# A change to a kernel

A Trainium2 kernel in raw Bass. Each change is traced through the code before it is run; then its result is given, and at the end why.

## The inputs

From the reference program:

~~~python
D_MODEL = 1024
BATCH = 1
SEQ = 256
DEPTH = 1
D_MIX = D_MODEL
ATTN_WIDTH = D_MIX // 2
CONV_WIDTH = D_MIX - ATTN_WIDTH
N_HEADS = 8
HEAD_DIM = ATTN_WIDTH // N_HEADS
CONV_KERNEL = 31
MOBA_BLOCK = 256
MOBA_TOPK = 3
Q_CHUNK = 64
ROPE_THETA = 10000.0
D_FF = -(-8 * D_MODEL // (3 * 256)) * 256
EPS = 1e-6
D_IN = 3 * ATTN_WIDTH + 2 * CONV_WIDTH
DEPTH_2 = 2
CHUNK = 64
Q_BLOCK = 128
N_MIXERS = 2
N_HEADS_2 = 16
HEAD_DIM_2 = 64
D_ATT = N_HEADS_2 * HEAD_DIM_2
SSM_GROUP = 16
D_SSM = D_MODEL
N_GROUPS = D_SSM // SSM_GROUP
STATE = 64
_FF_RAW = -(-8 * D_MODEL // 3)
D_FF_2 = -(-_FF_RAW // 256) * 256
N_FOX = (DEPTH_2 + 1) // 2
N_S5 = DEPTH_2 // 2
DT_MIN = 1e-3
DT_MAX = 1e-1
_drawn_inputs = setup_inputs
def setup_inputs(seed=0):
    out = dict(first_inputs(seed))
    for name, value in second_inputs(seed + 1).items():
        if name != "x":
            out[name + "_2"] = value
    return out
def setup_inputs(seed=0):
    import zlib
    import numpy as np
    out = dict(_drawn_inputs(seed))
    spreads = {}
    factors = {'norm1_g': 3.243,
     'glu_b': 3.31,
     'q_norm_g': 8.0,
     'k_norm_g': 8.0,
     'conv_ln_g': 3.288,
     'conv_ln_b': 3.356,
     'norm2_g': 2.704,
     'fox_q_gain_2': 4.9,
     'fox_k_gain_2': 4.862,
     's5_lam_re_2': 200.0,
     'mix_post_gain_2': 12.055,
     'ffn_pre_gain_2': 7.476,
     'ffn_post_gain_2': 42.208,
     's5_log_dt_2': 54.784,
     's5_lam_im_2': 50.032,
     's5_b_re_2': 64.0,
     's5_b_im_2': 64.0,
     's5_c_re_2': 64.0,
     's5_c_im_2': 64.0}
    for name, (base, spread) in spreads.items():
        noise = np.random.default_rng([zlib.crc32(name.encode()), seed]).standard_normal(out[name].shape)
        drawn = base * np.exp(spread * noise) if base else spread * noise
        out[name] = jnp.asarray(drawn.astype(out[name].dtype))
    for name, factor in factors.items():
        out[name] = (out[name] * factor).astype(out[name].dtype)
    return out
~~~

## The kernel

This version passes the check below. Parts that the changes do not touch are left out, as marked.

~~~python
import math
from contextlib import ExitStack
import numpy as np
import concourse.bass as bass
from concourse import mybir
F32 = mybir.dt.float32
F32R = mybir.dt.float32r
BF16 = mybir.dt.bfloat16
ACT = mybir.ActivationFunctionType
ALU = mybir.AluOpType
AX = mybir.AxisListType
P = 128
TOK = 256
RT = TOK // P
D = 1024
KT = D // P
# ... lines 17 to 29 left out
SC = 16
T = 8
NCH = TOK // T
GB = 4
NBLK = NG // GB
UNIT = 2048
RAW = 4
RING = 2
NEG = -3.0e38
NORMS = ("n1", "q", "k", "ln", "f1", "fp", "blk0", "blk1", "blk2", "blk3", "pm0", "f2", "pf0", "s", "pm1", "f3", "pf1")
NORM_COUNTS = {st: 1 if st in ("q", "k", "ln") or st[:3] == "blk" else RT for st in NORMS}
class Program:
# ... lines 42 to 46 left out
    KINDS = {
        "nat_ready": (("n1", "ao", "f1", "fp", "fo", "f2", "s", "f3"), 2),
        "transposed": (("n1", "ao", "f1", "fp", "fo", "f2", "s", "f3"), 8),
        "high_ready": (("n1", "ao", "f1", "fp", "fo", "f2", "s", "yg", "f3"), 8),
        "act_ready": (("n1", "ao", "f1", "fp", "fo", "f2", "s", "yg", "f3"), 8),
        "squares": (("n1", "f1", "fp", "pm0", "f2", "pf0", "s", "pm1", "f3", "pf1"), 2),
        "head_sums": (("q", "k", "ln", "blk0", "blk1", "blk2", "blk3"), 1),
        "var": (NORMS, NORM_COUNTS), "rstd": (NORMS, NORM_COUNTS),
        "first": (("o1", "f1", "o2", "f2", "o3", "f3"), 1),
        "x_ready": (("f1", "fp", "pm0", "pf0", "pm1", "pf1"), 2),
        "normed": (("pm0", "pf0", "pm1", "pf1"), 2),
        "sq": (("q", "k", "blk0", "blk1", "blk2", "blk3"), 2),
        "silu": (("f1", "f2", "f3"), FP), "prod": (("f1", "f2", "f3"), FP),
        "ghigh": (("f1", "f2", "f3"), FP), "glow": (("f1", "f2", "f3"), FP),
# ... lines 61 to 74 left out
    def sem(self, name):
        shared, _ = self.resolve(name)
        if shared not in self.sems:
            self.sems[shared] = self.ctx.enter_context(self.nc.semaphore(shared))
        return self.sems[shared]
    def past(self, name, value):
        return self.sem(name), self.resolve(name)[1] + value
    def plan_units(self):
# ... lines 83 to 113 left out
        ffn("f1", io["w_gate"][0], io["w_up"][0], io["w_down"][0])
# ... lines 115 to 119 left out
        ffn("f2", io["ffn_w_gate_2"][0], io["ffn_w_up_2"][0], io["ffn_w_down_2"][0])
# ... lines 121 to 123 left out
        ffn("f3", io["ffn_w_gate_2"][1], io["ffn_w_up_2"][1], io["ffn_w_down_2"][1])
    def place(self):
# ... lines 126 to 179 left out
        self.BB1, self.BB2 = pen("BB1", [P, NG, SC]), pen("BB2", [P, NG, SC])
        self.C12 = pen("C12", [P, 2, NG, SC])
        self.C1, self.C2 = self.C12[:, 0], self.C12[:, 1]
        self.F1, self.F2 = pen("F1", [P, NG, T + 1]), pen("F2", [P, NG, T + 1])
        self.G1, self.G2 = pen("G1", [P, NG, T]), pen("G2", [P, NG, T])
        pen = Pen(W0)
        self.rtb = pen("rtb", [P, 2, GB, T, SC])
        self.ob = pen("ob", [P, 2, GB, T + 1, SC])
        self.otmp = pen("otmp", [P, GB, T + 1, SC])
        self.rsb = pen("rsb", [P, 2, GB, P])
        self.ksb = pen("ksb", [P, 2, 2 * P])
        pen = Pen(W0)
        self.Bri = pen("Bri", [P, 2, NG, SC])
        self.btmp = pen("btmp", [P, NG, SC])
        self.AR, self.AI = pen("AR", [P, NG, T + 1]), pen("AI", [P, NG, T + 1])
# ... lines 195 to 238 left out
        self.Uall = pen("Uall", [P, 16, 4, NCH])
# ... lines 240 to 243 left out
        self.uT = self.nat[:].rearrange("p h (t j c) -> p h t j c", t=T, j=4)
        self.TTab = at("TTab", [P, NG, P], F32, R0)
        self.sgT, self.yoT = (at(n, [P, KT, TOK], F32, R0 + 8192 * i) for i, n in enumerate(("sgT", "yoT")))
        self.yoH, self.yoL = (at(n, [P, KT, TOK], F32R, R0 + 8192 * i) for i, n in ((2, "yoH"), (3, "yoL")))
        self.ygT = at("ygT", [P, KT, TOK], F32, self.where["Uall"])
        self.V = at("Vst", [P, NG, NCH], F32, self.where["actH"])
        self.W = at("Wst", [P, NG, NCH], F32, self.where["actL"])
        self.Ur = at("Ur", [P, 16, T, SC], F32, self.where["actL"])
        self.Vc = at("Vc", [P, 16, P], F32, self.where["actL"])
        self.Ysb = at("Ysb", [P, T, 16, SC], F32, self.where["CT"])
        self.ctmp1 = at("ctmp1", [P, NG, 16], F32, self.where["Uall"])
        self.ctmp2 = at("ctmp2", [P, NG, 16], F32, self.where["Uall"] + 4096)
# ... lines 256 to 258 left out
        self.Kd = dr("K_dram", [P, NBLK, 2 * P])
# ... lines 260 to 262 left out
    def load_unit(self, sp, n0, view, it=0):
        n = n0 + 4 * it
        if n0 >= RAW:
            sp.wait_ge(self.lo_done, n - RAW + 1)
        k = view.shape[1]
        dst = self.wraw[:, n0 % RAW, :].rearrange("p (k c) -> p k c", k=k)
        sp.dma_start(dst, view).then_inc(self.landed[n0 % RAW], 16)
    def split_high(self, act, n0, it=0):
# ... lines 271 to 275 left out
    def split_low(self, dve, n0, it=0):
# ... lines 277 to 280 left out
    def mm_features(self, pe, n0, bank, it=0, ready=None, order=range(KT)):
# ... lines 282 to 313 left out
    def mm_k_pair(self, pe, n0, base, xh, xl, k0, kn, waits=(), step=1, first=None):
# ... lines 315 to 342 left out
    def pe_turn(self, pe, st, banks, n=KT, scaled=True):
        def one(kt, r):
            out = self.tp_spot(kt, banks)[:, r * P:(r + 1) * P]
            cols = slice(kt * P, (kt + 1) * P)
            if scaled:
                return pe.matmul(out, self.x[:, r, cols], self.rdiag[:, r, :], start=True, stop=True)
            return pe.transpose(out, self.nat[:, r, cols], self.ident[:])
        early = len(banks) if scaled else 0
        for r in range(RT):
            pe.wait_ge(*self.past(st + "_nat_ready", r + 1))
            for kt in range(early):
                last = one(kt, r)
                if r == RT - 1:
                    last.then_inc(self.sem(st + "_transposed"), 1)
        for kt in range(early, n):
            if kt >= len(banks):
                pe.wait_ge(*self.past(st + "_act_ready", kt - len(banks) + 1))
            for r in range(RT):
                last = one(kt, r)
            last.then_inc(self.sem(st + "_transposed"), 1)
    def act_turn(self, act, st, banks, n=KT, gain=None):
        for kt in range(n):
            act.wait_ge(*self.past(st + "_transposed", kt + 1))
            g = 1.0 if gain is None else self.vec[:, gain + kt:gain + kt + 1]
            act.activation(self.actH[:, kt, :], self.tp_spot(kt, banks), ACT.Copy, scale=g)\
               .then_inc(self.sem(st + "_high_ready"), 1)
    def dve_turn(self, dve, st, banks, n=KT, gain=None):
        for kt in range(n):
            dve.wait_ge(*self.past(st + "_high_ready", kt + 1))
            hi = self.actH[:, kt, :].bitcast(F32)
            if gain is None:
                i = dve.tensor_tensor(self.actL[:, kt, :], self.tp_spot(kt, banks), hi, ALU.subtract)
            else:
                i = dve.scalar_tensor_tensor(self.actL[:, kt, :], self.tp_spot(kt, banks),
                                             self.vec[:, gain + kt:gain + kt + 1], hi, ALU.mult, ALU.subtract)
            i.then_inc(self.sem(st + "_act_ready"), 1)
    def act_squares(self, act, st, src, r, *ready):
        act.wait_ge(*ready)
        act.activation(self.nat[:, r, :], src, ACT.Square, accum_out=self.ss[:, r:r + 1])\
# ... lines 382 to 404 left out
    def dve_postnorm(self, dve, st, base, gain, gain_ready, gain_value):
        dve.wait_ge(*self.past(gain_ready, gain_value))
        g = gain[:].rearrange("p (a b) -> p a b", a=2)
# ... lines 408 to 417 left out
    def pe_pair(self, pe, st, n0, a, f0, it=0, f_step=0, ready=None):
# ... lines 419 to 425 left out
    def act_pair(self, act, st, n0, a, f0, it=0, f_step=0):
# ... lines 427 to 434 left out
        dst = self.gH[:, bass.ds(2 * f, 2), :] if f_step else self.gH[:, 2 * f:2 * f + 2, :]
        act.activation(dst, self.prod[:].rearrange("p (a b) -> p a b", a=2), ACT.Copy)\
           .then_inc(self.sem(st + "_ghigh"), 1)
    def dve_pair(self, dve, st, n0, a, f0, it=0, f_step=0):
# ... lines 439 to 452 left out
    def over_pairs(self, eng, one, prep=None):
# ... lines 454 to 456 left out
        with eng.Fori(0, (FP - 1) // 2) as it:
# ... lines 458 to 494 left out
    def pool_prep(self, pool, b0, it=0, step=0):
        b = b0 + step * it
        half = b0 // 2 + it if step else b0 // 2
        done = self.sem("prep_pool")
# ... lines 499 to 502 left out
        g = bass.ds(GB * b, GB) if step else slice(GB * b, GB * b + GB)
        def times(out, f, w, n):
            return pool.tensor_tensor(out, f[:, g, :].unsqueeze(3).to_broadcast([P, GB, n, SC]),
                                      w[:, g, :].unsqueeze(2).to_broadcast([P, GB, n, SC]), ALU.mult)
        if b0 > 0:
            pool.wait_ge(done, 6 * b)
        r, o, t = self.rtb[:, s], self.ob[:, s], self.otmp
        times(r, self.G1, self.BB1, T).then_inc(done, 1)
        times(t[:, :, 0:T, :], self.G2, self.BB2, T).then_inc(done, 1)
        pool.wait_ge(done, 6 * b + 2)
        pool.tensor_tensor(r, r, t[:, :, 0:T, :], ALU.add).then_inc(done, 1)
        times(o, self.F1, self.C1, T + 1).then_inc(done, 1)
        pool.wait_ge(done, 6 * b + 3)
        times(t[:], self.F2, self.C2, T + 1).then_inc(done, 1)
        pool.wait_ge(done, 6 * b + 5)
        pool.tensor_tensor(o, o, t[:], ALU.add).then_inc(done, 1)
    def pe_prep(self, pe, a, b0, it=0, step=0):
# ... lines 520 to 525 left out
        for i in range(GB):
# ... lines 527 to 529 left out
        for i in range(GB):
            last = pe.matmul(self.ps[32 * i:32 * i + 32, a + 3, 0:P],
                             self.rtb[:, s, i, T - 2:T, :].rearrange("p t c -> p (t c)"),
                             self.ob[:, s, i, 0:T, :].rearrange("p t c -> p (t c)"), start=True, stop=True)
        last.then_inc(self.sem("prep_kmul"), 1)
    def act_prep(self, act, a, b0, it=0, step=0):
# ... lines 536 to 540 left out
        act.activation(self.rsb[:, s], self.ps[:, a + 2, :].rearrange("p (i c) -> p i c", i=GB), ACT.Copy)\
# ... lines 542 to 546 left out
        g = bass.ds(GB * b, GB) if step else slice(GB * b, GB * b + GB)
        stored = self.sem(f"prep_stored{s}")
        act.dma_start(self.Rd[:, g, :], self.rsb[:, s]).then_inc(stored, 16)
        act.dma_start(self.Kd[:, bass.ds(b, 1) if step else slice(b, b + 1), :], self.ksb[:, s:s + 1])\
           .then_inc(stored, 16)
        act.dma_start(self.Od[:, g, :].rearrange("p g (t c) -> p g t c", c=SC),
                      self.ob[:, s, :, 1:T + 1, :]).then_inc(stored, 16)
# ... lines 554 to 621 left out
    def pe_heads(self, pe, st, src, heads, ready, value, banks, first_fill):
        pe.wait_ge(*self.past(ready, value))
        w = src.shape[-1]
        for f in range((heads[1] - heads[0]) // 2):
# ... lines 626 to 628 left out
            for i in range(2):
                for r in range(RT):
                    c = (2 * i + r) * P
                    last = pe.transpose(self.ps[0:w, banks[n % 2], c:c + P], src[:, r, heads[0] + 2 * f + i, :],
                                        self.ident[:])
            last.then_inc(self.sem(st + "_heads_in"), 1)
    def act_heads(self, act, st, dst, heads, banks, first_fill):
        w = dst.shape[0]
        for f in range((heads[1] - heads[0]) // 2):
# ... lines 638 to 640 left out
            act.activation(dst[:, h:h + 2, :], self.ps[0:w, banks[n % 2], :].rearrange("p (h t) -> p h t", h=2),
                           ACT.Copy).then_inc(self.sem(st + "_heads_out"), 1)
class Chain:
    def __init__(self, eng, sem):
        self.eng, self.sem, self.n = eng, sem, 0
# ... lines 646 to 649 left out
    def wait(self, n=None):
        self.eng.wait_ge(self.sem, self.n if n is None else n)
# ... lines 652 to 750 left out
def pool_s5_inputs(m, c, pool):
    s = m.small
    pool.wait_ge(*m.past("b_in", 16))
    z = [s[n][:].unsqueeze(2).to_broadcast([P, NG, SC]) for n in ("zr", "zi")]
# ... lines 755 to 759 left out
def pool_s5_powers(m, c, pool):
    powers(c, pool, m.AR, m.AI, (m.small["ar"][:], m.small["ai"][:]), m.atmp, m.atmp2, T + 1)
    pool.memset(m.zero1[:], 0.0).then_inc(m.sem("powers"), 1)
def s5_power_tables(m):
    up, dn = slice(0, 64), slice(64, 128)
    rev = slice(T - 1, None, -1)
    parts = []
    for out, top, sign_t, bottom, sign_b, ks in (
            (m.F1, m.AR, 1.0, m.AI, -1.0, slice(0, T + 1)), (m.F2, m.AI, -1.0, m.AR, -1.0, slice(0, T + 1)),
# ... lines 769 to 771 left out
def pool_s5_phases(m, c, pool):
# ... lines 773 to 775 left out
    while n < T:
# ... lines 777 to 779 left out
        c.step(pool.tensor_tensor(t[3], mg, mg, ALU.mult))
        c.wait()
        c.step(pool.tensor_tensor(cr, t[0], t[1], ALU.subtract))
        c.step(pool.tensor_scalar(ci, t[2], 2.0, None, ALU.mult))
        c.step(pool.tensor_copy(mg, t[3]))
        c.wait()
        n *= 2
    powers(c, pool, m.CT, m.ST, (cr, ci), m.ctmp1, m.ctmp2, NCH)
    c(pool.tensor_scalar(m.ST[64:128, :, :], m.ST[64:128, :, :], -1.0, None, ALU.mult))
    c.step(pool.memset(m.D0[:, :, 0:1], 0.0))
    c.step(pool.tensor_copy(m.D0[:, :, 1:NCH], mg.unsqueeze(2).to_broadcast([P, NG, NCH - 1])))
# ... lines 791 to 796 stand in the diff
def build(nc, io, out):
    with ExitStack() as ctx:
        m = Program(nc, ctx, io)
        sem, ps, first = m.sem, m.ps, m.first
        nmax, rsum, rinv = m.nmax, m.rsum, m.rinv
        block = ctx.enter_context(nc.Block())
        X_IN = io["x"][0]
        @block.sync
        def _(sp):
            for r in range(RT):
                sp.dma_start(m.x[:, r, :], X_IN[r * P:(r + 1) * P, :]).then_inc(sem(f"x_in{r}"), 16)
            def ffn(st, wg, wu):
                n = first[st + ".up"]
                def pair(n0, c, it):
                    for i, w in enumerate((wg, wu)):
                        v = w[:, bass.ds(c, 256)] if it is not None else w[:, c:c + 256]
                        m.load_unit(sp, n0 + i, v.rearrange("(k p) c -> p k c", p=P), 0 if it is None else it)
                pair(n, 0, None)
                with sp.Fori(0, (FP - 1) // 2) as it:
                    for j in range(2):
                        pair(n + 2 + 2 * j, 256 * (1 + j) + 512 * it, it)
                return n + 2 * FP
            n = 0
            starts = {first["f1.up"]: ("f1", io["w_gate"][0], io["w_up"][0]),
                      first["f2.up"]: ("f2", io["ffn_w_gate_2"][0], io["ffn_w_up_2"][0]),
                      first["f3.up"]: ("f3", io["ffn_w_gate_2"][1], io["ffn_w_up_2"][1])}
            while n < len(m.units):
                if n in starts:
                    n = ffn(*starts[n])
# ... lines 826 to 835 stand in the diff
                sp.wait_ge(*m.past("pf1_x_ready", r + 1))
                sp.dma_start(out[0, r * P:(r + 1) * P, :], m.x[:, r, :]).then_inc(sem("stored"), 16)
            sp.wait_ge(*m.past("stored", 16 * RT))
        @block.gpsimd
        def _(pool):
            c = pool_constants(m, pool)
            m.pool_rstd(pool, "n1", D, "n1_squares")
            pool.wait_ge(*m.past("qk_in", 16 * 2))
            for i in (0, 2):
                c(pool.tensor_scalar(m.qkg[:, i, :], m.qkg[:, i, :], HD ** -0.5, None, ALU.mult))
            for i in range(2):
# ... lines 847 to 860 left out
            def conv(k0, k1):
                acc = m.cacc[:, 2, :]
                for k in range(k0, k1):
                    w = m.taps[:, 4 * k + 2:4 * k + 3].to_broadcast([P, TOK])
                    src, out = m.hpad[:, 2, k:k + TOK], acc if k == 0 else m.ctmp[:]
                    c(pool.tensor_tensor(out, src, w, ALU.mult))
# ... lines 867 to 881 left out
            m.pool_rstd(pool, "f1", D, "f1_squares")
# ... lines 883 to 893 left out
            m.pool_rstd(pool, "fp", D, "fp_squares")
# ... lines 895 to 905 left out
            m.pool_rstd(pool, "f2", D, "f2_squares")
# ... lines 907 to 911 left out
                g = slice(16 * j, 16 * j + 16)
                pool.tensor_tensor(m.V[:, g, :], m.V[:, g, :], m.CT[:, g, :], ALU.mult).then_inc(sem("vc"), 1)
            for j in range(4):
                pool.wait_ge(*m.past("zs_done", j + 1))
                g = slice(16 * j, 16 * j + 16)
                pool.tensor_tensor(m.W[:, g, :], m.W[:, g, :], m.CT[:, g, :], ALU.mult).then_inc(sem("zc"), 1)
            m.pool_rstd(pool, "pm1", D, "pm1_squares")
            m.pool_rstd(pool, "f3", D, "f3_squares")
            m.pool_rstd(pool, "pf1", D, "pf1_squares")
        @block.tensor
        def _(pe):
# ... lines 923 to 929 stand in the diff
                if name == "v":
                    pe.wait_ge(*m.past("glu", 4))
                for h in range(2):
                    m.mm_half_k(pe, first[name] + h, banks, h)
            m.pe_heads(pe, "a1", m.qn[:].rearrange("p r (h d) -> p r h d", d=HD), (0, H1), "q_ready", 2, (2, 3), 0)
            m.pe_heads(pe, "a1", m.kn[:].rearrange("p r (h d) -> p r h d", d=HD), (0, H1), "k_ready", 2, (2, 3),
                       H1 // 2)
            pe.wait_ge(*m.past("a1_heads_out", H1))
            pe.wait_ge(*m.past("v_out", 2))
            def conv_and_norm(i):
                h, part = divmod(i, 3)
# ... lines 941 to 959 left out
                                             start=(j == 0), stop=(j == 3))
                    last.then_inc(sem("ln_second"), 1)
            m.pe_attention(pe, "a1", (0, H1), m.qt, m.kt1, m.vn, m.p1, m.pt1, (4, 5), (6, 7),
                           lambda r, h: ps[:, r, h * HD:(h + 1) * HD], conv_and_norm)
            m.pe_turn(pe, "ao", (0, 1, 2), n=4, scaled=False)
            n = first["o1"]
            ao = (("ao_act_ready", 1),)
            m.mm_k_pair(pe, n, 4, m.actH, m.actL, 0, KT, ao)
            pe.wait_ge(*m.past("ln_diag", 2))
            pe.matmul(ps[:, 3, 0:TOK], m.ones[:], m.diag[:], start=True, stop=True).then_inc(sem("ln_spread"), 1)
            m.mm_k_pair(pe, n + 1, 4, m.actH, m.actL, 2, KT, (("ao_act_ready", 3),))
# ... lines 971 to 980 stand in the diff
                for k in range(KT):
                    xh, xl = m.actH[:, k, r * P:(r + 1) * P], m.actL[:, k, r * P:(r + 1) * P]
                    o = ps[:, 0, H2 * r:H2 * r + H2]
                    pe.matmul(o, xh, m.wfH[:, k, :], start=(k == 0), stop=False)
                    pe.matmul(o, xh, m.wfL[:, k, :], start=False, stop=False)
                    last = pe.matmul(o, xl, m.wfH[:, k, :], start=False, stop=(k == KT - 1))
            last.then_inc(sem("f_done"), 1)
            n = first["fox"]
            for i, banks in enumerate(((4, 5), (6, 7), (4, 5))):
                if i == 2:
                    pe.wait_ge(*m.past("fox_out", 2))
# ... lines 992 to 1018 left out
                if i % 3 == 2:
                    return
                i = i // 3 * 2 + i % 3
                if i == 0:
                    pe.wait_ge(*m.past("half_out", 2))
                if i == 8:
                    pe.wait_ge(*m.past("fox_out", 14))
                m.mm_quarter(pe, n + 12 + i // 4, (4, 5), i // 4 % 2, i % 4)
            m.pe_attention(pe, "a2", (8, 16), m.qt2, m.kt2, m.va, m.p2, m.pt2, (0, 1), (2, 3),
                           lambda r, h: ps[:, 6 + r, (h - 8) * HD:(h - 7) * HD], others_b)
            m.pe_turn(pe, "fo", (0, 1, 2, 3), scaled=False)
            for i in range(4):
# ... lines 1031 to 1040 stand in the diff
            pe.wait_ge(*m.past("ut_d", 2))
            for h in range(2):
                for t in range(T):
                    i = T * h + t
                    last = pe.transpose(ps[:, 4 + i // 4, (i % 4) * P:(i % 4 + 1) * P],
                                        m.uT[:, h, t, :, :].rearrange("p j c -> p (j c)"), idn[:])
                    if i % 4 == 3:
                        last.then_inc(sem("u_chunked"), 1)
            for q in range(16):
                if q % 8 == 0:
                    pe.wait_ge(*m.past("ur_a", q // 8 + 1))
                    pe.wait_ge(*m.past("ur_d", q // 8 + 1))
# ... lines 1053 to 1059 left out
            for q in range(16):
                for j in range(4):
                    last = pe.matmul(ps[32 * j:32 * j + 32, 4 + q // 4, (q % 4) * P:(q % 4 + 1) * P],
                                     m.Uall[:, q, j, :], m.RTab[:, 16 * j + q, :], start=True, stop=True)
# ... lines 1064 to 1066 left out
                if q % 4 == 0:
                    pe.wait_ge(*m.past("vc_a" if q % 8 == 0 else "vc_d", q // 8 + 1))
                last = pe.transpose(ps[:, q // 4, (q % 4) * P:(q % 4 + 1) * P], m.Vc[:, q, :], idn[:])
                if q % 4 == 3:
                    last.then_inc(sem("v_turned"), 1)
            def swap(j, src, bank, ready, value, done):
                pe.wait_ge(*m.past(ready, value))
                pe.matmul(ps[:, bank, :], m.swap[:],
                          src[:, 16 * j:16 * j + 16, :].rearrange("p g c -> p (g c)"), start=True, stop=True)\
                  .then_inc(sem(done), 1)
            pe.wait_ge(*m.past("vo_a", 2))
            for j in range(4):
# ... lines 1079 to 1091 stand in the diff
            for h in range(2):
                pe.wait_ge(*m.past("y_out_a", h + 1))
                pe.wait_ge(*m.past("y_out_d", h + 1))
                for t in range(T):
                    i = T * h + t
                    last = pe.transpose(ps[:, 4 + i // 4, (i % 4) * P:(i % 4 + 1) * P],
                                        m.Ysb[:, t, 8 * h:8 * h + 8, :].rearrange("p q c -> p (q c)"), idn[:])
                last.then_inc(sem("y_turned"), 1)
            for i in range(4):
                m.mm_features(pe, first["glu"] + i, i, ready="yg_act_ready" if i == 0 else None,
                              order=Y_ORDER)
            for i in range(4):
# ... lines 1104 to 1110 stand in the diff
            s5 = {k: v[:] for k, v in m.small.items()}
            for t, name in ((m.vectors, "vectors"), (m.lamdt, "lamdt")):
                act.dma_start(t[:], io[name]).then_inc(sem(name + "_in"), 16)
            for r in range(RT):
# ... lines 1115 to 1121 stand in the diff
            act.dma_start(m.rope[:], io["rope"]).then_inc(sem("qk_in"), 16)
            act.dma_start(m.Bri[:], io["s5_b"]).then_inc(sem("b_in"), 16)
            act.dma_start(m.C12[:], io["s5_c"]).then_inc(sem("c_in"), 16)
            act.wait_ge(*m.past("lamdt_in", 16))
            act.activation(s5["dt"], s5["ldt"], ACT.Exp).then_inc(sem("dt"), 1)
            m.split_high(act, 2)
            m.split_high(act, 3)
            m.split_high(act, 4)
            for j in range(4):
                act.wait_ge(m.used, first["u"] + 3 + j // 2)
                act.activation(m.csig[:, j, :], ps[:, 2 + j // 2, (j % 2) * TOK:(j % 2 + 1) * TOK], ACT.Sigmoid,
                               bias=m.vec[:, GLUB + 4 + j:GLUB + 5 + j]).then_inc(sem("sig"), 1)
# ... lines 1134 to 1178 left out
            m.act_turn(act, "ao", (0, 1, 2), n=4)
            act.wait_ge(*m.past("powers", 1))
            for out, src, sign in s5_power_tables(m)[:4]:
                act.activation(out, src, ACT.Copy, scale=sign).then_inc(sem("tables_a"), 1)
            m.split_high(act, 12)
            act.wait_ge(*m.past("ln_second", 1))
            act.wait_ge(*m.past("ln_normed", 1))
            def cv_high(j):
                act.wait_ge(*m.past("cv_silu", j + 1))
                act.activation(m.actH[:, 4 + j, :], m.csq[:, j, :], ACT.Copy).then_inc(sem("cv_high"), 1)
            for j in range(4):
                act.activation(m.csq[:, j, :], m.cacc[:, j, :], ACT.Silu, scale=m.vec[:, LNG + j:LNG + j + 1],
                               bias=m.vec[:, LNB + j:LNB + j + 1]).then_inc(sem("cv_silu"), 1)
                if j > 0:
                    cv_high(j - 1)
            cv_high(3)
            m.split_high(act, 13)
# ... lines 1196 to 1202 stand in the diff
                m.act_squares(act, "fp", m.x[:, r, :], r, *m.past("fp_x_ready", r + 1))
            for i in range(2):
                act.wait_ge(*m.past(f"prep_stored{i}", 48 * (NBLK // 2) + 1))
            act.dma_start(m.wf[:], io["fox_w_in_2"][0][:, 4 * D:4 * D + H2].rearrange("(k p) c -> p k c", p=P))\
               .then_inc(sem("wf_in"), 16)
# ... lines 1208 to 1214 stand in the diff
            act.wait_ge(*m.past("f_abs", 1))
            act.activation(m.fl[:, 2], m.fl[:, 1], ACT.Exp, scale=-1.0).then_inc(sem("f_exp"), 1)
            act.wait_ge(*m.past("f_exp", 1))
            act.activation(m.fl[:, 3], m.fl[:, 2], ACT.Ln, bias=1.0).then_inc(sem("f_ln"), 1)
            n = first["fox"]
            def block_out(i, banks):
                act.wait_ge(m.used, n + 2 * i + 2)
                half = i // 3 if i < 6 else i - 6
                for r in range(RT):
                    b = ps[:, banks[r], :]
                    if i < 6 and i % 3 < 2:
# ... lines 1226 to 1228 left out
                    else:
                        f, dst = (ACT.Copy, m.va) if i < 6 else (ACT.Sigmoid, m.ga)
                        act.activation(dst[:, r, 512 * half:512 * half + 512], b, f).then_inc(sem("fox_out"), 1)
# ... lines 1232 to 1251 left out
                for j in units_done(h):
                    if j % 2 == 1:
                        block_out(j // 2, (6, 7) if h < 8 else (4, 5))
                        block_squares(j // 2)
                    m.split_high(act, n + j + 2)
                if h == 7:
                    m.act_heads(act, "a2", m.kt2, (8, 16), (2, 3), 8)
                    m.act_heads(act, "a2", m.qt2, (8, 16), (2, 3), 12)
            m.act_turn(act, "fo", (0, 1, 2, 3))
            n = first["o2"]
            for i in range(3):
# ... lines 1263 to 1269 stand in the diff
            m.act_norms(act, "pf0", "s", 0, "f2_first", n)
            act.dma_start(m.RTab[:], m.Rd).then_inc(sem("r_in"), 16)
# ... lines 1272 to 1278 stand in the diff
                   .then_inc(sem("yo_high"), 1)
            m.split_high(act, n + 1)
            for i in range(4):
                if i % 2 == 0:
                    act.wait_ge(m.used, n + i + 1)
                    act.activation(m.uT[:, :, :, i, :], ps[:, i, :].rearrange("p (h c t) -> p h t c", h=2, t=T),
                                   ACT.Copy).then_inc(sem("ut_a"), 1)
                if i < 3:
                    m.split_high(act, n + 2 + i)
            for h in range(2):
                act.wait_ge(*m.past("u_chunked", 2 * h + 1))
# ... lines 1290 to 1292 left out
            for b in range(2):
                act.wait_ge(*m.past("u_turned", b + 1))
                act.activation(m.Uall[:, 4 * b:4 * b + 4, :, :],
                               ps[:, b, :].rearrange("p (q j c) -> p q j c", q=4, j=4), ACT.Copy)\
                   .then_inc(sem("u_out_a"), 1)
            for b in (0, 2):
                act.wait_ge(*m.past("v_done", b + 1))
                act.activation(m.Vc[:, 4 * b:4 * b + 4, :], ps[:, 4 + b, :].rearrange("p (q s) -> p q s", q=4),
                               ACT.Copy).then_inc(sem("vc_a"), 1)
            for b in (0, 2):
                act.wait_ge(*m.past("v_turned", b + 1))
# ... lines 1304 to 1309 stand in the diff
                act.activation(m.Ysb[:, :, 4 * b:4 * b + 4, :].rearrange("p t q c -> p q t c"),
                               ps[:, b, :].rearrange("p (q t c) -> p q t c", q=4, t=T), ACT.Copy)\
                   .then_inc(sem("y_out_a"), 1)
            for i, kt in enumerate(Y_ORDER + (None,)):
                if kt is not None:
                    act.wait_ge(*m.past("y_sum", i + 1))
                    act.activation(m.ygT[:, kt, :], m.ygT[:, kt, :], ACT.Gelu_apprx_tanh).then_inc(sem("gelu"), 1)
                if i > 0:
                    act.wait_ge(*m.past("gelu", i))
                    act.activation(m.actH[:, Y_ORDER[i - 1], :], m.ygT[:, Y_ORDER[i - 1], :], ACT.Copy)\
                       .then_inc(sem("yg_high_ready"), 1)
            n = first["glu"]
            for i in range(4):
                act.wait_ge(m.used, n + i + 1)
                act.activation(m.sgT[:, 2 * i:2 * i + 2, :], ps[:, i, :].rearrange("p (k t) -> p k t", k=2), ACT.Sigmoid)\
                   .then_inc(sem("glu_sig"), 1)
                m.split_high(act, n + 2 + i)
                if i > 0:
                    yo_high(i - 1)
            yo_high(3)
            n = first["o3"]
# ... lines 1331 to 1337 stand in the diff
        @block.vector
        def _(dve):
            c = Chain(dve, sem("dve_chain"))
            s5 = {k: v[:] for k, v in m.small.items()}
# ... lines 1342 to 1348 stand in the diff
                dve.wait_ge(*m.past("sig", j + 1))
                dve.scalar_tensor_tensor(m.hpad[:, j, TAPS - 1:], ps[:, j // 2, (j % 2) * TOK:(j % 2 + 1) * TOK],
                                         m.vec[:, GLUB + j:GLUB + j + 1], m.csig[:, j, :], ALU.add, ALU.mult)\
                   .then_inc(sem("glu"), 1)
            m.split_low(dve, 5)
            dve.wait_ge(*m.past("angle", 1))
            dve.scalar_tensor_tensor(s5["ab"], s5["thr"], -1.0, s5["thr"], ALU.mult, ALU.max)\
               .then_inc(sem("abs_angle"), 1)
            taps_left = [(k, j) for k in range(TAPS) for j in range(2)]
            steps = {}
            def conv(count):
                for _ in range(min(count, len(taps_left))):
                    k, j = taps_left.pop(0)
                    w = m.taps[:, 4 * k + j:4 * k + j + 1]
                    src = m.hpad[:, j, k:k + TOK]
                    if k == 0:
                        if j == 0:
                            dve.wait_ge(*m.past("glu", 4))
                        i = dve.tensor_scalar(m.cacc[:, j, :], src, w, m.vec[:, DWB + j:DWB + j + 1], ALU.mult, ALU.add)
                    else:
                        c.wait(steps[j])
                        i = dve.scalar_tensor_tensor(m.cacc[:, j, :], src, w, m.cacc[:, j, :], ALU.mult, ALU.add)
# ... lines 1371 to 1436 left out
            m.dve_turn(dve, "ao", (0, 1, 2), n=4)
# ... lines 1438 to 1442 left out
            for out, src, sign in s5_power_tables(m)[4:]:
                dve.tensor_scalar(out, src, sign, None, ALU.mult).then_inc(sem("tables_d"), 1)
# ... lines 1445 to 1447 left out
            m.split_low(dve, 12)
            for j in range(4):
                dve.wait_ge(*m.past("cv_high", j + 1))
                dve.tensor_tensor(m.actL[:, 4 + j, :], m.csq[:, j, :], m.actH[:, 4 + j, :].bitcast(F32),
                                  ALU.subtract).then_inc(sem("conv_low"), 1)
            m.split_low(dve, 13)
            m.split_low(dve, 14)
            def residual(st, base, first, used):
                for r in range(RT):
                    dve.wait_ge(*(m.past(first, 1) if r == 0 else (m.used, used)))
                    xr = m.x[:, r, :].rearrange("p (a b) -> p a b", a=2)
# ... lines 1459 to 1471 stand in the diff
            dve.wait_ge(*m.past("f_done", 1))
            dve.wait_ge(*m.past("fb_in", 16))
            c(dve.tensor_tensor(m.fl[:, 0], ps[:, 0, 0:2 * H2].rearrange("p (r h) -> p r h", r=2),
                                m.fb[:].unsqueeze(1).to_broadcast([P, RT, H2]), ALU.add))
            dve.scalar_tensor_tensor(m.fl[:, 1], m.fl[:, 0], -1.0, m.fl[:, 0], ALU.mult, ALU.max)\
               .then_inc(sem("f_abs"), 1)
            dve.wait_ge(*m.past("f_ln", 1))
            dve.scalar_tensor_tensor(m.fl[:, 1], m.fl[:, 0], 0.0, m.fl[:, 3], ALU.min, ALU.subtract)\
               .then_inc(sem("logf"), 1)
            def head_sums(blk):
                st = f"blk{blk}"
# ... lines 1483 to 1525 left out
            def half_out(half, banks, done):
# ... lines 1527 to 1529 left out
                for r in range(RT):
                    dve.tensor_tensor(m.nat[:, r, 64 * h0:64 * h0 + 512].rearrange("p (h d) -> p h d", d=HD),
                                      ps[:, banks[r], :].rearrange("p (h d) -> p h d", d=HD),
                                      rinv[:, r, h0:h0 + 8].unsqueeze(2).to_broadcast([P, 8, HD]), ALU.mult)\
                       .then_inc(sem(done), 1)
            second = False
            m.dve_attention(dve, "a2", (0, 8), m.pt2, nmax, (0, 1), (2, 3), others)
            half_out(0, (4, 5), "half_out")
            second = True
            m.dve_attention(dve, "a2", (8, 16), m.pt2, nmax, (0, 1), (2, 3), others)
            half_out(1, (6, 7), "half_out")
            dve.wait_ge(*m.past("fox_out", 16))
            for r in range(RT):
                dve.wait_ge(*m.past("half_out", 3 + r))
# ... lines 1544 to 1564 stand in the diff
                    dve.wait_ge(m.used, n + i + 1)
                    dve.tensor_copy(m.uT[:, :, :, i, :], ps[:, i, :].rearrange("p (h c t) -> p h t c", h=2, t=T))\
                       .then_inc(sem("ut_d"), 1)
                if i < 3:
                    m.split_low(dve, n + 2 + i)
            for h in range(2):
                dve.wait_ge(*m.past("u_chunked", 2 * h + 2))
                dve.tensor_copy(m.Ur[:, 8 * h:8 * h + 8, 4:8, :].rearrange("p q t c -> p t q c"),
                                ps[:, 5 + 2 * h, :].rearrange("p (t q c) -> p t q c", t=4, q=8))\
                   .then_inc(sem("ur_d"), 1)
            for b in range(2, 4):
                dve.wait_ge(*m.past("u_turned", b + 1))
                dve.tensor_copy(m.Uall[:, 4 * b:4 * b + 4, :, :],
# ... lines 1578 to 1606 left out
            for b in (1, 3):
                dve.wait_ge(*m.past("y_done", b + 1))
                dve.tensor_copy(m.Ysb[:, :, 4 * b:4 * b + 4, :].rearrange("p t q c -> p q t c"),
                                ps[:, b, :].rearrange("p (q t c) -> p q t c", q=4, t=T)).then_inc(sem("y_out_d"), 1)
# ... lines 1611 to 1615 left out
            for i, kt in enumerate(Y_ORDER):
# ... lines 1617 to 1619 left out
                dve.scalar_tensor_tensor(m.ygT[:, kt, :].rearrange("p (c t) -> p t c", t=T), m.uT[:, h, :, j, :],
# ... lines 1621 to 1630 left out
                   .then_inc(sem("yo_low"), 1)
            n = first["glu"]
            for i in range(4):
                dve.wait_ge(*m.past("glu_sig", i + 1))
                t = slice(2 * i, 2 * i + 2)
                dve.tensor_tensor(m.yoT[:, t, :], m.ygT[:, t, :], m.sgT[:, t, :], ALU.mult).then_inc(sem("gated"), 1)
                m.split_low(dve, n + 2 + i)
                if i > 0:
                    yo_low(i - 1)
            yo_low(3)
            n = first["o3"]
            for i in range(1, 4):
# ... lines 1643 to 1649 stand in the diff
BIG = ["x", "w_in", "w_out", "w_gate", "w_up", "w_down", "fox_w_in_2", "fox_b_f_2", "fox_w_out_2", "s5_w_in_2",
       "s5_w_glu_2", "s5_w_out_2", "mix_post_gain_2", "ffn_post_gain_2", "ffn_w_gate_2", "ffn_w_up_2",
       "ffn_w_down_2"]
def rope_table():
    pos = np.arange(TOK, dtype=np.float32)
    inv = np.float32(10000.0) ** (-np.arange(0, HD, 2, dtype=np.float32) / np.float32(HD))
    ang = pos[:, None] * inv[None, :]
    cos, sin = np.cos(ang), np.sin(ang)
    table = np.stack([np.concatenate([cos, cos], 1), np.concatenate([-sin, sin], 1)], 1).astype(np.float32)
    return table.reshape(RT, P, 2, HD).transpose(1, 0, 2, 3)
def lay_out(inputs):
    a = {name: np.asarray(inputs[name]) for name in inputs}
    pieces = lambda v: v.reshape(-1, P).T
# ... lines 1663 to 1669 left out
    arrays["lamdt"] = np.stack([twice(a["s5_lam_re_2"][0].T), twice(a["s5_lam_im_2"][0].T),
# ... lines 1671 to 1688 left out
~~~

## The check

Each version is built for the chip and then run in the instruction-level simulator with its race detector on. The run must end, and the outputs must be finite and agree with the reference within bounds. A version can fail by a data race, a semaphore race, a deadlock, NaN or inf, wrong values, a read of memory that it has not written, or a refusal by the build. The simulator fills memory that was never written with NaN and refuses most reads of bytes that still belong to an earlier tile.

## Change 1, to the kernel above

~~~diff
--- before.py
+++ after.py
@@ -791,6 +791,11 @@
     c.wait()
     pool.memset(m.zero1[:], 0.0).then_inc(m.sem("phases"), 1)
 N1, N2, MIXPRE, FFNPRE, GLUB, DWB, LNG, LNB, SKIP = 0, 8, 16, 32, 48, 56, 60, 64, 68
+def load_kernels(m, eng, quad):
+    src = m.Kd.rearrange("(i h c) (j q) w -> h q c j i w", i=GB, h=2, q=4)[1, quad]
+    for t in range(T):
+        dst = m.TTab[SC * t:SC * t + SC, 16 * quad:16 * quad + 16, :].rearrange("c (j i) w -> c j i w", j=4)
+        eng.dma_start(dst, src[:, :, :, P - SC * t:2 * P - SC * t]).then_inc(m.sem(f"kernels_in{quad}"), 16)
 def units_done(h):
     done = lambda h: 6 + 3 * h // 4 if h <= 8 else 12 + (h - 8) // 2
     return range(done(h), done(h + 1))
@@ -826,10 +831,8 @@
                 else:
                     if n == first["o3"] + 1:
                         sp.wait_ge(*m.past("v_done", 4))
-                        for t in range(T):
-                            sp.dma_start(m.TTab[SC * t:SC * t + SC].rearrange("c (b i) w -> c b i w", i=GB),
-                                         m.Kd.rearrange("(i h c) b w -> h c b i w", i=GB, h=2)[
-                                             1, :, :, :, P - SC * t:2 * P - SC * t]).then_inc(sem("t_in"), 16)
+                        for q in range(2):
+                            load_kernels(m, sp, q)
                     m.load_unit(sp, n, m.units[n][0])
                     n += 1
             for r in range(RT):
@@ -923,7 +926,7 @@
             idn = m.ident
             pe.wait_ge(*m.past("consts", 1))
             m.keep_warm(pe, 7, 8)
-            m.pe_turn(pe, "n1", (4, 5, 6, 7))
+            m.pe_turn(pe, "n1", (4, 5, 6, 7, 2, 3))
             for i in range(4):
                 m.mm_features(pe, first["u"] + i, i, ready="n1_act_ready" if i == 0 else None)
             for name, banks in (("q", (4, 5)), ("k", (6, 7)), ("v", (0, 1))):
@@ -971,10 +974,10 @@
             m.mm_k_pair(pe, n + 2, 4, m.actH, m.actL, 4, KT, (("conv_low", 1),))
             m.mm_k_pair(pe, n + 3, 4, m.actH, m.actL, 6, KT, (("conv_low", 3),), first="o1_first")
             m.keep_warm(pe, 3, 8)
-            m.pe_turn(pe, "f1", (0, 1, 2, 3))
+            m.pe_turn(pe, "f1", (0, 1, 2, 3, 6, 7))
             m.pe_ffn(pe, "f1", 4, prep=True)
             m.keep_warm(pe, 4)
-            m.pe_turn(pe, "fp", (0, 1, 2, 3))
+            m.pe_turn(pe, "fp", (0, 1, 2, 3, 4, 5))
             pe.wait_ge(*m.past("fp_act_ready", KT))
             pe.wait_ge(*m.past("wf_split", 2))
             for r in range(RT):
@@ -1031,10 +1034,10 @@
                 m.mm_k_pair(pe, first["o2"] + i, 4, m.actH, m.actL, 2 * i, KT,
                             (("fo_act_ready", 2 * i + 1),), first="o2_first" if i == 3 else None)
             m.keep_warm(pe, 3)
-            m.pe_turn(pe, "f2", (0, 1, 2, 3))
+            m.pe_turn(pe, "f2", (0, 1, 2, 3, 6, 7))
             m.pe_ffn(pe, "f2", 4)
             m.keep_warm(pe, 7)
-            m.pe_turn(pe, "s", (4, 5, 6, 7))
+            m.pe_turn(pe, "s", (4, 5, 6, 7, 2, 3))
             for i in range(4):
                 m.mm_features(pe, first["s"] + i, i, ready="s_act_ready" if i == 0 else None)
             pe.wait_ge(*m.past("ut_a", 2))
@@ -1079,13 +1082,14 @@
                 swap(j, m.V, 4 + j, "vo_d", 2, "vs_done")
             for j in range(4):
                 swap(j, m.W, j, "scanned", j + 1, "zs_done")
-            pe.wait_ge(*m.past("t_in", 16 * T))
             pe.wait_ge(*m.past("o_in", 16))
             pe.wait_ge(*m.past("states", 4))
             for q in range(16):
+                if q % 4 == 0:
+                    pe.wait_ge(*m.past(f"kernels_in{q // 4}", 16 * T))
                 for j in range(4):
                     o = ps[32 * j:32 * j + 32, q // 4, (q % 4) * P:(q % 4 + 1) * P]
-                    pe.matmul(o, m.Uall[:, q, j, :], m.TTab[:, 16 * j + q, :], start=True, stop=False)
+                    pe.matmul(o, m.Uall[:, q, j, :], m.TTab[:, 16 * (q // 4) + 4 * j + q % 4, :], start=True, stop=False)
                     last = pe.matmul(o, m.X33[:, 16 * j + q, 0:NCH], m.OTab[:, 16 * j + q, :], start=False, stop=True)
                 if q % 4 == 3:
                     last.then_inc(sem("y_done"), 1)
@@ -1104,7 +1108,7 @@
                 m.mm_k_pair(pe, first["o3"] + i, 4, m.yoH, m.yoL, 2 * i, KT, (("yo_low", i + 1),), step=0,
                             first="o3_first" if i == 3 else None)
             m.keep_warm(pe, 3)
-            m.pe_turn(pe, "f3", (0, 1, 2, 3))
+            m.pe_turn(pe, "f3", (0, 1, 2, 3, 6, 7))
             m.pe_ffn(pe, "f3", 4)
         @block.scalar
         def _(act):
@@ -1115,7 +1119,7 @@
                 m.act_squares(act, "n1", m.x[:, r, :], r, *m.past(f"x_in{r}", 16))
             m.split_high(act, 0)
             act.wait_ge(*m.past("vectors_in", 16))
-            m.act_turn(act, "n1", (4, 5, 6, 7), gain=N1)
+            m.act_turn(act, "n1", (4, 5, 6, 7, 2, 3), gain=N1)
             m.split_high(act, 1)
             act.dma_start(m.qkg[:].rearrange("p a d -> p (a d)"), io["head_gains"].to_broadcast([P, 4 * HD]))\
                .then_inc(sem("qk_in"), 16)
@@ -1196,7 +1200,7 @@
             m.split_high(act, 14)
             for r in range(RT):
                 m.act_squares(act, "f1", m.x[:, r, :], r, *m.past("f1_x_ready", r + 1))
-            m.act_turn(act, "f1", (0, 1, 2, 3), gain=N2)
+            m.act_turn(act, "f1", (0, 1, 2, 3, 6, 7), gain=N2)
             m.split_high(act, 15)
             m.act_ffn(act, "f1", 4, prep=True)
             for r in range(RT):
@@ -1208,7 +1212,7 @@
             act.dma_start(m.fb[:], io["fox_b_f_2"].to_broadcast([P, H2])).then_inc(sem("fb_in"), 16)
             act.dma_start(m.gb[0][:], io["mix_post_gain_2"][0:1, :].to_broadcast([P, D])).then_inc(sem("gain0_in"), 16)
             act.dma_start(m.gb[1][:], io["ffn_post_gain_2"][0:1, :].to_broadcast([P, D])).then_inc(sem("gain1_in"), 16)
-            m.act_turn(act, "fp", (0, 1, 2, 3), gain=MIXPRE)
+            m.act_turn(act, "fp", (0, 1, 2, 3, 4, 5), gain=MIXPRE)
             act.wait_ge(*m.past("wf_in", 16))
             act.activation(m.wfH[:], m.wf[:], ACT.Copy).then_inc(sem("wf_high"), 1)
             m.split_high(act, first["fox"] + 1)
@@ -1263,7 +1267,7 @@
                 m.split_high(act, n + 2 + i)
             m.act_norms(act, "pm0", "f2", 4, "o2_first", n + 4)
             act.dma_start(m.gb[0][:], io["mix_post_gain_2"][1:2, :].to_broadcast([P, D])).then_inc(sem("gain0_in"), 16)
-            m.act_turn(act, "f2", (0, 1, 2, 3), gain=FFNPRE)
+            m.act_turn(act, "f2", (0, 1, 2, 3, 6, 7), gain=FFNPRE)
             m.split_high(act, n + 5)
             m.act_ffn(act, "f2", 4)
             n = first["s"]
@@ -1272,7 +1276,7 @@
             act.dma_start(m.OTab[:], m.Od).then_inc(sem("o_in"), 16)
             act.wait_ge(*m.past("pf0_normed", 2))
             act.dma_start(m.gb[1][:], io["ffn_post_gain_2"][1:2, :].to_broadcast([P, D])).then_inc(sem("gain1_in"), 16)
-            m.act_turn(act, "s", (4, 5, 6, 7), gain=MIXPRE + 8)
+            m.act_turn(act, "s", (4, 5, 6, 7, 2, 3), gain=MIXPRE + 8)
             def yo_high(i):
                 act.wait_ge(*m.past("gated", i + 1))
                 act.activation(m.yoH[:, 2 * i:2 * i + 2, :], m.yoT[:, 2 * i:2 * i + 2, :], ACT.Copy)\
@@ -1304,6 +1308,8 @@
                 act.activation(m.V[:].rearrange("p (j q) c -> p q j c", j=4)[:, 4 * b:4 * b + 4],
                                ps[:, b, :].rearrange("p (q j c) -> p q j c", q=4, j=4), ACT.Copy)\
                    .then_inc(sem("vo_a"), 1)
+            for q in range(2, 4):
+                load_kernels(m, act, q)
             m.split_high(act, n + 5)
             for b in (0, 2):
                 act.wait_ge(*m.past("y_done", b + 1))
@@ -1331,7 +1337,7 @@
             for i in range(1, 4):
                 m.split_high(act, n + 1 + i)
             m.act_norms(act, "pm1", "f3", 4, "o3_first", n + 4)
-            m.act_turn(act, "f3", (0, 1, 2, 3), gain=FFNPRE + 8)
+            m.act_turn(act, "f3", (0, 1, 2, 3, 6, 7), gain=FFNPRE + 8)
             m.split_high(act, n + 5)
             m.act_ffn(act, "f3", 4)
             m.act_norms(act, "pf1", None, 0, "f3_first", len(m.units))
@@ -1342,7 +1348,7 @@
             m.dve_scale(dve, "n1")
             m.split_low(dve, 0)
             dve.wait_ge(*m.past("vectors_in", 16))
-            m.dve_turn(dve, "n1", (4, 5, 6, 7), gain=N1)
+            m.dve_turn(dve, "n1", (4, 5, 6, 7, 2, 3), gain=N1)
             for i in range(1, 5):
                 m.split_low(dve, i)
             for j in range(4):
@@ -1459,13 +1465,13 @@
                     dve.tensor_tensor(xr, xr, m.acc_row(base, r), ALU.add).then_inc(sem(st + "_x_ready"), 1)
             residual("f1", 4, "o1_first", m.first["o1"] + 4)
             m.dve_scale(dve, "f1")
-            m.dve_turn(dve, "f1", (0, 1, 2, 3), gain=N2)
+            m.dve_turn(dve, "f1", (0, 1, 2, 3, 6, 7), gain=N2)
             m.split_low(dve, 15)
             m.dve_ffn(dve, "f1", 4)
             n = first["fox"]
             residual("fp", 0, "f1_first", n)
             m.dve_scale(dve, "fp")
-            m.dve_turn(dve, "fp", (0, 1, 2, 3), gain=MIXPRE)
+            m.dve_turn(dve, "fp", (0, 1, 2, 3, 4, 5), gain=MIXPRE)
             dve.wait_ge(*m.past("wf_high", 1))
             dve.tensor_tensor(m.wfL[:], m.wf[:], m.wfH[:].bitcast(F32), ALU.subtract).then_inc(sem("wf_split"), 2)
             m.split_low(dve, n + 1)
@@ -1544,21 +1550,21 @@
                 dve.wait_ge(*m.past("fo_gated", r + 1))
                 t = m.nat[:, r, 512:D]
                 dve.tensor_tensor(t, t, m.ga[:, r, 512:D], ALU.mult).then_inc(sem("fo_nat_ready"), 1)
+            m.dve_turn(dve, "fo", (0, 1, 2, 3))
             for j in units_done(15):
                 m.split_low(dve, n + j + 2)
-            m.dve_turn(dve, "fo", (0, 1, 2, 3))
             n = first["o2"]
             for i in range(3):
                 m.split_low(dve, n + 2 + i)
             m.dve_postnorm(dve, "pm0", 4, m.gb[0], "gain0_in", 16)
             m.dve_scale(dve, "f2")
-            m.dve_turn(dve, "f2", (0, 1, 2, 3), gain=FFNPRE)
+            m.dve_turn(dve, "f2", (0, 1, 2, 3, 6, 7), gain=FFNPRE)
             m.split_low(dve, n + 5)
             m.dve_ffn(dve, "f2", 4)
             m.dve_postnorm(dve, "pf0", 0, m.gb[1], "gain1_in", 16)
             n = first["s"]
             m.dve_scale(dve, "s")
-            m.dve_turn(dve, "s", (4, 5, 6, 7), gain=MIXPRE + 8)
+            m.dve_turn(dve, "s", (4, 5, 6, 7, 2, 3), gain=MIXPRE + 8)
             m.split_low(dve, n + 1)
             for i in range(4):
                 if i % 2 == 1:
@@ -1643,7 +1649,7 @@
                 m.split_low(dve, n + 1 + i)
             m.dve_postnorm(dve, "pm1", 4, m.gb[0], "gain0_in", 32)
             m.dve_scale(dve, "f3")
-            m.dve_turn(dve, "f3", (0, 1, 2, 3), gain=FFNPRE + 8)
+            m.dve_turn(dve, "f3", (0, 1, 2, 3, 6, 7), gain=FFNPRE + 8)
             m.split_low(dve, n + 5)
             m.dve_ffn(dve, "f3", 4)
             m.dve_postnorm(dve, "pf1", 0, m.gb[1], "gain1_in", 32)
~~~

### Trace

1. The hunks in order.
 - New `load_kernels(m, eng, quad)`: eight DMAs from `Kd` into `TTab[16t:16t+16, 16*quad:16*quad+16]`, semaphore `kernels_in{quad}`.
 - SP: the eight `t_in` DMAs become `load_kernels` for quads 0 and 1.
 - PE: turns `n1` and `s` use banks (4,5,6,7,2,3); `f1`, `f2`, `f3` use (0,1,2,3,6,7); `fp` uses (0,1,2,3,4,5).
 - PE y loop: the `t_in` wait is replaced by a `kernels_in{q//4}` wait at each q%4==0; the `TTab` index becomes `16*(q//4)+4*j+q%4`.
 - ACT: the same six bank tuples; `load_kernels` for quads 2 and 3 after `vo_a`.
 - DVE: the same six bank tuples; `dve_turn("fo")` moves ahead of the `units_done(15)` split.

2. Do all three engines agree on banks? n1, s: (4,5,6,7,2,3) in `pe_turn`, `act_turn`, `dve_turn`. f1, f2, f3: (0,1,2,3,6,7) three times each. fp: (0,1,2,3,4,5) three times. `ao` and `fo` are untouched everywhere. The body of `tp_spot` is left out; it takes `kt` and `banks` alike on every engine, so the spots agree. Bank numbers stay below 8.

3. Turn counts with six banks. `early = len(banks)` = 6. For r=0, PE waits `nat_ready` 1 and writes kt 0..5; for r=1 it waits 2, and each of kt 0..5 increments `transposed`, giving 6. Late loop: kt=6 waits `act_ready` 6-6+1=1, kt=7 waits 2; `transposed` ends at 8. ACT needs `transposed` kt+1, DVE needs `high_ready` kt+1, and DVE's increment releases the reused bank. kt=6 falls on kt=0's bank by cyclic use, and `act_ready` 1 follows both the ACT read (through `high_ready`) and the DVE read. The totals declared in `KINDS` (8) are unchanged, so offsets hold.

4. Can an early write in f1 hit a bank still being read? o1 accumulates with base 4, so `residual("f1", 4, ...)` reads banks 4..7, probably 6,7 for r=1. PE's r=0 writes to 6,7 need `f1_nat_ready` 1. DVE code has `residual` for both r and only then `dve_scale(dve, "f1")`, and the Trainium skill's PSUM page says the VectorE queue is strict FIFO. Is FIFO enough as completion order? The DVE page warns that a same-engine read after write is not safe, but this is a PSUM read already behind a later DVE instruction. The scale of r=0 lies behind the residual of r=1, and it writes what releases PE. So the read of 6,7 is over. Bodies of `dve_scale` and `acc_row` are left out.

5. f2 and f3, banks 6,7. `dve_postnorm("pm0", 4, ...)` and `("pm1", 4, ...)` read the base-4 accumulation before `dve_scale` releases PE. ACT's squares of that accumulation feed `pm0_squares`, the pool's rstd and then the postnorm, so ACT's reads come earlier too. s, banks 2,3: `dve_postnorm("pf0", 0, ...)` likewise precedes `dve_scale(dve, "s")`. Closed by that order.

6. fp, banks 4,5. These held the gate and up results of f1's pairs. Their last readers (silu, product) feed the down projection, whose result the `residual("fp", 0, "f1_first", n)` waits for through `used`. `keep_warm(pe, 4)` also writes bank 4, but on PE and earlier in issue; the PSUM page says matmuls complete in program order. n1, banks 2,3: nothing printed uses them before; u's features write banks 0..3 afterwards.

7. What follows each turn? n1 and s: `mm_features` into bank 0 carries `ready=..._act_ready`, so banks 2 and 3 are written after all eight features were consumed. fp: `pe.wait_ge(*m.past("fp_act_ready", KT))` stands before the `f_done` matmuls and before fox into (4,5). f2, f3: the first pair goes to a=4, so banks 4,5, which the turn does not use; later pairs come after the features' waits on eight `act_ready`.

8. f1 has `prep=True`. `pe_prep` writes bank `a + 3` and ACT reads `a + 2`: with a=4, banks 7 and 6, which now hold kt 5 and 4 of the turn. Could the first prep be issued before the first pair has waited for the features? `over_pairs(self, eng, one, prep=None)` and `pe_prep`'s opening waits are left out. If the pair goes first, its feature waits cover ACT's and DVE's reads. This cannot be closed from printed lines; it remains an open risk, not a finding.

9. `load_kernels` source. `Kd` is [128, 16, 256]. "(i h c) (j q) w" with i=4, h=2, c=16, q=4, j=4; `[1, quad]` leaves c, j, i, w. Block b = 4j+quad; group g = 4b+i = 16j+4quad+i. Destination index is 16quad+4j+i. The w slice for t=0 is 128:256, for t=3 is 80:208, for t=7 is 16:144: 128 wide each and in bounds. Both sides are [16,4,4,128], four dims as before.

10. PE index. q=0,j=0: old group 0, new index 0; inverse gives j=0, quad=0, i=0, group 0. q=6,j=2: group 38; new index 16+8+2=26; quad=1, j=2, i=2 gives 32+4+2=38. q=15,j=3: group 63; index 48+12+3=63; quad=3, j=3, i=3 gives 48+12+3=63. `Uall`, `X33` and `OTab` keep the old indices, which matches.

11. Counts. Each quad has T=8 DMAs of 16, 128 in all; PE waits `16 * T` = 128 on that quad's own semaphore. All increments are needed, so the DMA page's warning about partial counts is met. Partitions 16t..16t+15 for t=0..7 cover 128; the quads' free ranges are disjoint, so PE reading quad 0 while quad 3 lands touches no common bytes.

12. Old contents under `TTab`. SP still waits `v_done` 4. ACT has no such wait; does it need one? ACT waits `v_turned` for b=2, value 3, before its second `vo_a`. PE increments `v_turned` after its whole `v_done` loop, and matmuls complete in order, so `v_turned` 3 implies `v_done` 4. `Kd` writes: ACT waited on both `prep_stored` counts long before, so its own DMAs follow them; SP is behind that through `r_in` and `v_done`. Later reuse by `sgT` and `yoT` comes after the glu matmuls, hence after all `TTab` reads.

13. Deadlock around the new loads? SP at first["o3"]+1 waits for `v_done` only, as before. ACT issues quads 2 and 3 with no wait, before `split_high(n + 5)` and before its `y_done` waits. PE needs `kernels_in2` only at q=8. No cycle.

14. The fo move. `units_done(15)` = range(15,16), so the moved split is unit fox+17, which is o2+1. ACT does `split_high` of it before `act_turn("fo")`. `pe_turn("fo")` needs `fo_act_ready` from DVE and not that low part. Unit o2+2 = fox+18 loads at `lo_done` fox+15, already reached. o2's first unit is split earlier. After its turn DVE splits o2+1, then o2+2 onward, so the unit order of `lo_done` is kept. No cycle.

15. Semaphores: one name removed, four added. The shared-name scheme reduces the total; the full number cannot be formed from the printed lines, and three more is a small growth.

16. Weighing. No fault was found in counts, indices, or orders. The riskiest new access is ACT's DMA write into `TTab`, closed by `act.wait_ge(*m.past("v_turned", b + 1))`. The remaining doubt is the f1 prep in banks 6,7, where lines are left out; were it faulty, a race would be met first. The forecast is a pass.

Verdict before the run: it passes the check (chance of passing: 82 in 100).

### Result

The version passed the check.

## Why change 1 passed

A near version failed with a semaphore race:

~~~text
SemaphoreRace: PE (I-4599) waits for semaphore $110 t_in_sp >= 128, which can be met by SP (I-387) (incremented it to 16), SP (I-388) (incremented it to 32), SP (I-389) (incremented it to 48), SP (I-390) (incremented it to 64), SP (I-391) (incremented it to 80), SP (I-392) (incremented it to 96), SP (I-393) (incremented it to 112), SP (I-394) (incremented it to 128) and also by SP (I-395) (incremented it to 144), SP (I-396) (incremented it to 160), SP (I-397) (incremented it to 176), SP (I-398) (incremented it to 192), SP (I-399) (incremented it to 208), SP (I-400) (incremented it to 224), SP (I-401) (incremented it to 240), SP (I-402) (incremented it to 256): on hardware the wait may pass a [cut]
~~~

From that version to this one:

~~~diff
--- before.py
+++ after.py
@@ -792,9 +792,9 @@
     pool.memset(m.zero1[:], 0.0).then_inc(m.sem("phases"), 1)
 N1, N2, MIXPRE, FFNPRE, GLUB, DWB, LNG, LNB, SKIP = 0, 8, 16, 32, 48, 56, 60, 64, 68
-def load_kernels(m, eng, quad, done):
+def load_kernels(m, eng, quad):
     src = m.Kd.rearrange("(i h c) (j q) w -> h q c j i w", i=GB, h=2, q=4)[1, quad]
     for t in range(T):
         dst = m.TTab[SC * t:SC * t + SC, 16 * quad:16 * quad + 16, :].rearrange("c (j i) w -> c j i w", j=4)
-        eng.dma_start(dst, src[:, :, :, P - SC * t:2 * P - SC * t]).then_inc(m.sem(done), 16)
+        eng.dma_start(dst, src[:, :, :, P - SC * t:2 * P - SC * t]).then_inc(m.sem(f"kernels_in{quad}"), 16)
 def units_done(h):
     done = lambda h: 6 + 3 * h // 4 if h <= 8 else 12 + (h - 8) // 2
@@ -833,5 +833,5 @@
                         sp.wait_ge(*m.past("v_done", 4))
                         for q in range(2):
-                            load_kernels(m, sp, q, "t_in_sp")
+                            load_kernels(m, sp, q)
                     m.load_unit(sp, n, m.units[n][0])
                     n += 1
@@ -1087,5 +1087,5 @@
             for q in range(16):
                 if q % 4 == 0:
-                    pe.wait_ge(*m.past("t_in_sp" if q < 8 else "t_in_act", 16 * T * (q // 4 % 2 + 1)))
+                    pe.wait_ge(*m.past(f"kernels_in{q // 4}", 16 * T))
                 for j in range(4):
                     o = ps[32 * j:32 * j + 32, q // 4, (q % 4) * P:(q % 4 + 1) * P]
@@ -1310,5 +1310,5 @@
                    .then_inc(sem("vo_a"), 1)
             for q in range(2, 4):
-                load_kernels(m, act, q, "t_in_act")
+                load_kernels(m, act, q)
             m.split_high(act, n + 5)
             for b in (0, 2):
~~~

The easiest place to break was the handoff of `TTab` from the loads to PE. It is now filled in four quads, and PE starts on quad 0 while later quads may still be landing.

The rule comes from the message: a wait meant for one set of DMAs must not be reachable with increments of other DMAs on the same semaphore that are ordered neither after the wait nor after the increments it counts. The Trainium skill's DMA page agrees. A DMA's 16 increments come from up to 16 engines that finish independently, so two transfers sharing a semaphore can fill each other's count.

In the near version quads 0 and 1 both incremented `t_in_sp`. PE waited for 128 before quad 0, while 16 DMAs would bring it to 256. Parts of SP I-395 to I-402 could stand in for unlanded parts of I-387 to I-394. Quads 2 and 3 shared `t_in_act` in the same pattern; the shown text names only the SP pair.

Here `.then_inc(m.sem(f"kernels_in{quad}"), 16)` gives each quad its own semaphore. Eight DMAs bring exactly 128, and `pe.wait_ge(*m.past(f"kernels_in{q // 4}", 16 * T))` needs all of them. The former `t_in` also had exactly eight DMAs and a wait for all 128.

The address order matches as well: old group `16 * j + q` is stored at `16 * (q // 4) + 4 * j + q % 4`.

On a chip. No chip run of this version is shown, and a pass in the simulator leaves that open.

The trace in hindsight. The forecast was right. Step 11 decided it: 8 × 16 = 128 on each quad's own semaphore, all needed by the wait. Steps 9 and 10 recount correctly, group 38 at index 26 included. Steps 4 to 8 lean on left-out bodies, among them `keep_warm`, `acc_row`, `dve_scale`, `pe_pair` and the opening of `pe_prep`. Step 12 assumes the left-out lines between the two PE loops. The pass settles step 8's doubt about f1's prep in banks 6 and 7, and step 15's semaphore total, for the build and simulator only.

To carry over. When one batch of DMAs is split so that a consumer waits part by part, check that each part has its own semaphore, or that every increment its wait does not count is ordered after the wait or after the increments it counts.
